# A change to a kernel

A Trainium2 kernel in Tile. Each change is traced through the code before it is run; then its result is given, and at the end why.

## The inputs

From the reference program:

~~~python
D_MODEL = 1024
BATCH = 1
SEQ = 1024
DEPTH = 1
N_META = 16
Q_BLOCK = 128
ATT_HEADS = 8
ATT_KV_HEADS = 2
HEAD_DIM = 64
ATT_W = ATT_HEADS * HEAD_DIM
KV_W = ATT_KV_HEADS * HEAD_DIM
IDX_HEADS = 8
IDX_DIM = 64
TOPK_MAX = 256
ROPE_THETA = 10000.0
CONV_W = D_MODEL // 2
CONV_K = 3
D_FF = 256 * ((8 * D_MODEL // 3 + 255) // 256)
LN_EPS = 1e-5
DEEPNORM_ALPHA = (2.0 * DEPTH) ** 0.25
DEEPNORM_BETA = (8.0 * DEPTH) ** -0.25
PROJ_WIDTHS = (ATT_W, KV_W, KV_W, IDX_HEADS * IDX_DIM, IDX_DIM, IDX_HEADS,
               CONV_W, CONV_W, CONV_W, D_MODEL, D_MODEL)
PROJ_W = sum(PROJ_WIDTHS)
kernel_name = "hybrid_dsa_shortconv_macaron_deepnorm"
_drawn_inputs = setup_inputs
def setup_inputs(seed: int = 0) -> dict:
    key = jax.random.key(seed)
    ks = jax.random.split(key, 20)
    f32 = jnp.float32
    def nrm(k, shape, fan_in, scale=1.0):
        return jax.random.normal(k, shape, f32) * (scale * fan_in ** -0.5)
    def gain(k):
        return 1.0 + 0.02 * jax.random.normal(k, (DEPTH, D_MODEL), f32)
    def bias(k):
        return 0.02 * jax.random.normal(k, (DEPTH, D_MODEL), f32)
    beta = DEEPNORM_BETA
    return {
        "x": jax.random.normal(ks[0], (BATCH, SEQ, D_MODEL), f32),
        "meta_tokens": jax.random.normal(ks[1], (N_META, D_MODEL), f32),
        "ffn1_w_gate": nrm(ks[2], (DEPTH, D_MODEL, D_FF), D_MODEL),
        "ffn1_w_up": nrm(ks[3], (DEPTH, D_MODEL, D_FF), D_MODEL),
        "ffn1_w_down": nrm(ks[4], (DEPTH, D_FF, D_MODEL), D_FF, beta),
        "ln1_g": gain(ks[5]),
        "ln1_b": bias(ks[6]),
        "w_in": nrm(ks[7], (DEPTH, D_MODEL, PROJ_W), D_MODEL),
        "conv_w": nrm(ks[8], (DEPTH, CONV_K, CONV_W), CONV_K),
        "w_att_out": nrm(ks[9], (DEPTH, ATT_W, D_MODEL), ATT_W, beta),
        "w_conv_out": nrm(ks[10], (DEPTH, CONV_W, D_MODEL), CONV_W, beta),
        "w_o": nrm(ks[11], (DEPTH, D_MODEL, D_MODEL), D_MODEL, beta),
        "ln2_g": gain(ks[12]),
        "ln2_b": bias(ks[13]),
        "ffn2_w_gate": nrm(ks[14], (DEPTH, D_MODEL, D_FF), D_MODEL),
        "ffn2_w_up": nrm(ks[15], (DEPTH, D_MODEL, D_FF), D_MODEL),
        "ffn2_w_down": nrm(ks[16], (DEPTH, D_FF, D_MODEL), D_FF, beta),
        "ln3_g": gain(ks[17]),
        "ln3_b": bias(ks[18]),
    }
def setup_inputs(seed=0):
    import zlib
    import numpy as np
    out = dict(_drawn_inputs(seed))
    spreads = {}
    factors = {'meta_tokens': 6.29,
     'w_att_out': 2.788,
     'ln2_g': 2.864,
     'ln2_b': 2.72,
     'ln3_g': 2.875,
     'ln3_b': 2.903}
    for name, (base, spread) in spreads.items():
        noise = np.random.default_rng([zlib.crc32(name.encode()), seed]).standard_normal(out[name].shape)
        drawn = base * np.exp(spread * noise) if base else spread * noise
        out[name] = __import__('jax').numpy.asarray(drawn.astype(out[name].dtype))
    for name, factor in factors.items():
        out[name] = (out[name] * factor).astype(out[name].dtype)
    return out
~~~

## The kernel

This version passes the check below. Parts that the changes do not touch are left out, as marked.

~~~python
from contextlib import ExitStack
from itertools import zip_longest
import numpy as np
import concourse.bass as bass
import concourse.tile as tile
from concourse import mybir
from concourse.masks import make_identity
from concourse._compat import with_exitstack
F32 = mybir.dt.float32
F32R = mybir.dt.float32r
I32 = mybir.dt.int32
BF16 = mybir.dt.bfloat16
AF = mybir.ActivationFunctionType
OP = mybir.AluOpType
PSUM = bass.MemoryType.PSUM
DRAM = bass.MemoryType.DRAM
D = 1024
KT = D // 128
SEQ = 1024
META = 16
L = SEQ + META
NT = SEQ // 128
DFF = 2816
FT = DFF // 128
TOPK = 256
BETWEEN = [" ", " ", " ", " ", " ", " ", "0011"]
GB_EARLY = "".join(BETWEEN).count("g")
LAG = 3
SHORT1, SHORT2 = 6, 6
LATE = 96
WO_EARLY = 7
SEARCH = [[7, 5, 3, 1], [6, 4, 2]]
ORDER = [0, 1, 2, 3, 4, 5, 6, 7]
THETA = 10000.0
EPS = 1e-5
ALPHA = 2.0 ** 0.25
HEADS = 8
ISCALE = 512.0 ** -0.5
NEG = -3.0e38
FAR = 1.0e30
O_Q, O_K, O_V, O_QI, O_KI, O_WI, O_U, O_B, O_C, O_GA, O_GB = (
    0, 512, 640, 768, 1280, 1344, 1352, 1864, 2376, 2888, 3912)
ALL = [(0, 346), (346, 346), (692, 348)]
REAL = [(16, 512), (528, 512)]
CONV = [(14, 342), (356, 342), (698, 342)]
TOKENS = [(0, META)] + [(META + 128 * i, 128) for i in range(NT)]
def key_chunks(i):
    n = META + 128 * (i + 1)
    if n < 256:
        return [(0, 256)]
    if n <= 512:
        return [(0, n)]
    if n <= 1024:
        return [(0, n // 2), (n // 2, n // 2)]
    return list(ALL)
def chunk_list(n, sizes):
    out, at = [], 0
    for s in sizes:
        out.append(list(range(at, at + s)))
        at += s
    assert at == n
    return out
class Slots:
    def __init__(self, raw, hi, lo):
        self.pools = raw, hi, lo
    def raw(self):
        return self.pools[0].tile([128, 1024], F32, name="raw")
    def hi(self, dt=F32R):
        return self.pools[1].tile([128, 1024], dt, name="hi")
    def lo(self):
        return self.pools[2].tile([128, 1024], F32R, name="lo")
class Block:
    def __init__(self, ctx, tc, a, dbg=None):
        self.ctx, self.tc, self.nc, self.a, self.dbg = ctx, tc, tc.nc, a, dbg or {}
        nc = self.nc
        base = ctx.enter_context(tc.tile_pool(name="base", bufs=1))
        self.xh = base.tile([128, KT, L], F32R, name="xh")
        self.xl = base.tile([128, KT, L], F32R, name="xl")
        self.ident = base.tile([128, 128], F32, name="ident")
        make_identity(nc, self.ident)
        self.eps = base.tile([128, 1], F32, name="eps")
        nc.vector.memset(self.eps, EPS)
        self.eps4 = base.tile([128, 1], F32, name="eps4")
        nc.vector.memset(self.eps4, 4.0 * EPS)
        self.small = ctx.enter_context(tc.tile_pool(name="small", bufs=4))
        self.wi = base.tile([128, NT, HEADS], F32, name="wi")
        self.cw = base.tile([128, 12], F32, name="cw")
        self.kept = base.tile([128, NT - 1], F32, name="kept")
        dram = ctx.enter_context(tc.tile_pool(name="dram", bufs=1, space=DRAM))
        self.h1 = dram.tile([SEQ, D], F32, name="h1")
        self.qs = dram.tile([128, HEADS, SEQ], F32, name="qs")
        self.qis = dram.tile([128, HEADS, SEQ], F32, name="qis")
        self.kh = dram.tile([64, 3, L], F32, name="kh")
        self.kl = dram.tile([64, 3, L], F32, name="kl")
        self.siga = dram.tile([KT, 128, SEQ], F32, name="siga")
        self.z = dram.tile([KT, 128, SEQ], F32, name="z")
        self.vd = dram.tile([128, 9, 2, 2, 64], F32, name="vd")
        self.hd = dram.tile([FT // 2, 7, 128, 1024], F32, name="hd")
    def pool(self, ctx, name, bufs=1, side="left"):
        return ctx.enter_context(self.tc.tile_pool(name=name, bufs=bufs, side=side, reuse_waits="tile"))
    def weights(self, ctx, raw, hi, lo):
        return Slots(*(self.pool(ctx, n, b, "right") for n, b in (("rawp", raw), ("hip", hi), ("lop", lo))))
    def weights_left(self, ctx, raw, hi, lo):
        return Slots(*(self.pool(ctx, n, b) for n, b in (("rawp", raw), ("hip", hi), ("lop", lo))))
    def banks(self, ctx, **tags):
        assert sum(tags.values()) <= 8
        self.bank_tags = tags
        self.psp = ctx.enter_context(self.tc.tile_pool(name="psp", bufs=1, space=PSUM, reuse_waits="tile"))
    def ps(self, name="ps"):
        return self.psp.tile([128, 512], F32, name=name, bufs=self.bank_tags[name])
    def split(self, hi, lo, src, lo_eng):
        self.nc.scalar.copy(hi, src)
        lo_eng.tensor_tensor(lo, src, hi.bitcast(F32), OP.subtract)
    def slab_load(self, w, col, kt=KT, m=128, slots=None):
        raw = (slots or self.slots).raw()[:, :kt * m].rearrange("p (k m) -> p k m", k=kt)
        self.nc.sync.dma_start(raw, w[:, col:col + m].rearrange("(k p) m -> p k m", p=128))
        return raw
    def slab(self, w, col, lo_eng, kt=KT, m=128, raw=None, slots=None):
        slots = slots or self.slots
        raw = self.slab_load(w, col, kt, m, slots) if raw is None else raw
        hi = slots.hi()[:, :kt * m].rearrange("p (k m) -> p k m", k=kt)
        lo = slots.lo()[:, :kt * m].rearrange("p (k m) -> p k m", k=kt)
        self.split(hi, lo, raw, lo_eng)
        return hi, lo
    def rows(self, w, row, lo_eng, pool, raw=None):
        raw = pool.tile([128, 1024], F32, name="dr", bufs=2) if raw is None else raw
        self.nc.sync.dma_start(raw, w[row:row + 128, :])
        hi = pool.tile([128, 1024], F32R, name="dh")
        lo = pool.tile([128, 1024], F32R, name="dl")
        self.split(hi, lo, raw, lo_eng)
        return hi, lo
    def mm3(self, out, wh, wl, xh, xl, start, stop):
        mm = self.nc.tensor.matmul
        mm(out, wh, xh, start=start, stop=False)
        mm(out, wh, xl, start=False, stop=False)
        mm(out, wl, xh, start=False, stop=stop)
    def project(self, w, o, n, kt=KT, x=None, tag="ps"):
        wh, wl = w
        xh, xl = x or (self.xh, self.xl)
        ps = self.ps(tag)
        m = wh.shape[2]
        for k in range(kt):
            self.mm3(ps[:m, :n], wh[:, k, :], wl[:, k, :], xh[:, k, o:o + n], xl[:, k, o:o + n],
                     k == 0, k == kt - 1)
        return ps
    def turn(self, src, p, hi, lo, tag):
        nc = self.nc
        ps = self.ps(tag)
        psv = ps.rearrange("q (j c) -> q j c", j=4)
        for j in range(4):
            nc.tensor.transpose(psv[:, j, :p], src[:, 128 * j:128 * j + 128], self.ident[:p, :p])
        nc.scalar.copy(hi, psv[:, :, :p])
        nc.vector.tensor_tensor(lo, psv[:, :, :p], hi.bitcast(F32), OP.subtract)
    def to_stream(self, y, col, p, tag="pt", halves=(0, 1)):
        for half in halves:
            hi, lo = (x[:, 4 * half:4 * half + 4, col:col + p] for x in (self.xh, self.xl))
            self.turn(y[:p, 512 * half:512 * half + 512], p, hi, lo, tag)
    def load_ln(self, tile, g, b):
        out = []
        for v in (g, b):
            t = tile()
            self.nc.sync.dma_start(t, v.to_broadcast([128, D]))
            out.append(t)
        return out
    def residual(self, yv, ps, first, total):
        nc = self.nc
        if first and total is None:
            nc.vector.scalar_tensor_tensor(yv, yv, ALPHA, ps, op0=OP.mult, op1=OP.add)
        elif first:
            nc.vector.scalar_tensor_tensor(yv, yv, ALPHA, ps, op0=OP.mult, op1=OP.add, accum_out=total)
        elif total is not None:
            nc.vector.scalar_tensor_tensor(yv, ps, 1.0, yv, op0=OP.mult, op1=OP.add, accum_out=total)
        else:
            nc.vector.tensor_tensor(yv, ps, yv, OP.add)
    def layer_norm(self, y, p, sums, gb, eng, junk, eps=None):
# ... lines 176 to 178 left out
        new = lambda n: self.small.tile([128, 1], F32, name=n, bufs=6)[:p]
# ... lines 180 to 188 left out
    def short_norm(self, y, p, sums, gb, junk, z, parts=1, dst=None, eps=None):
# ... lines 190 to 192 left out
        new = lambda n: self.small.tile([128, 1], F32, name=n, bufs=6)[:p]
# ... lines 194 to 204 left out
    def ffn(self, pools, y, tokens, cols, wg, wu, wd, ln, done, up=None, first=(None, None), ahead=None, hook=None,
# ... lines 206 to 208 left out
        chunks = chunk_list(FT, [1] + [2] * 9 + [3])
        hs, ws = {}, {}
        def gate_up(f):
            g = first[0] if f == 0 and first[0] else self.slab(wg, 128 * f, nc.vector)
            u = first[1] if f == 0 and first[1] else self.slab(wu, 128 * f, nc.vector, slots=up)
            hh = hpool.tile([128, L], F32R, name="hh")
            hl = hpool.tile([128, L], F32R, name="hl")
            for c, (o, n) in enumerate(cols):
# ... lines 217 to 220 left out
                s = hpool.tile([128, max(c[1] for c in cols)], F32, name="s", bufs=2)
# ... lines 222 to 230 left out
        def down(c):
            fs = chunks[c]
            last = c == len(chunks) - 1
            gb = self.load_ln(lambda: dpool.tile([128, D], F32, name="dr", bufs=2), *ln) if last else None
            later = []
            for t, (col, p) in enumerate(tokens):
                sums = self.small.tile([128, 2], F32, name="sums", bufs=6) if last else None
# ... lines 238 to 275 left out
        down(len(chunks) - 1)
    def chain(self, ps, stat, mov, start):
        mm = self.nc.tensor.matmul
        for j, ((wh, wl), (xh, xl)) in enumerate(zip(stat, mov)):
            mm(ps, wh, xh, start=start and j == 0, stop=False, skip_group_check=True)
            mm(ps, wh, xl, start=False, stop=False, skip_group_check=True)
            mm(ps, wl, xh, start=False, stop=j == len(stat) - 1, skip_group_check=True)
    def ring(self, up, n):
        return (self.slots, self.slots, up, up)[n % 4]
    def halves_gate_up(self, up, sp, X, wg, wu, hd, before):
        nc = self.nc
        V, P, S = nc.vector, nc.gpsimd, nc.scalar
        N = FT // 2
        count = [0]
        raws, sums, ops = {}, {}, {}
        mv = {n: [(h[:, k], l[:, k]) for k in range(4)] for n, (h, l) in X.items()}
        def load(j, w):
            if j < N:
                W = (wg, wu)[w]
                raws[j, w] = [self.slab_load(W, 128 * f, slots=p).rearrange("p k m -> p (k m)")
                              for f, p in ((j, self.slots), (j + N, up))]
        def group(names, srcs):
            slots = self.ring(up, count[0])
            count[0] += 1
            hi, lo = slots.hi(), slots.lo()
            n = 1024 // len(srcs)
            for i, src in enumerate(srcs):
                self.split(hi[:, n * i:n * i + n], lo[:, n * i:n * i + n], src, V)
            v = lambda x, i: x[:, 512 * i:512 * i + 512].rearrange("p (k m) -> p k m", k=4)
            for i, name in enumerate(names):
                ops[name] = [(v(hi, i)[:, k], v(lo, i)[:, k]) for k in range(4)]
        def first(j, w):
            if j < N:
                r1, r2 = raws[j, w]
                group([(j, w, "A11"), (j, w, "A12")], [r1])
                s = sums[j, w] = sp.tile([128, 1024], F32, name="ws")
                P.tensor_tensor(s[:, 512:], r2[:, :512], r2[:, 512:], OP.add)
                P.tensor_tensor(s[:, :512], s[:, 512:], r1[:, :512], OP.subtract)
                P.tensor_tensor(r2[:, :512], r1[:, :512], r2[:, :512], OP.subtract)
                P.tensor_tensor(r1[:, 512:], r1[:, 512:], s[:, :512], OP.subtract)
        def second(j, w):
            if j < N:
                group([(j, w, "S2"), (j, w, "S1")], [sums[j, w]])
        def third(j, w):
            group([(j, w, "S3"), (j, w, "A22")], [raws[j, w][1]])
        def fourth(j):
            group([(j, 0, "S4"), (j, 1, "S4")], [raws[j, w][0][:, 512:] for w in range(2)])
        for w in range(2):
            load(0, w)
        for w in range(2):
            first(0, w)
        for w in range(2):
            second(0, w)
        st = before()
        pair = {"P1": ("A11", "11"), "P2": ("A12", "21"), "P3": ("S4", "22"), "P4": ("A22", "T4"), "P5": ("S1", "T1"),
                "P6": ("S2", "T2"), "P7": ("S3", "T3")}
        bank = {}
        def product(j, w, n):
            a, x = pair[n]
            tag = {"P2": "b", "P5": "c", "P3": "c"}.get(n, "a")
            if n in ("P1", "P2", "P5"):
                bank[w, tag] = self.ps(tag)
            self.chain(bank[w, tag], ops.pop((j, w, a)), mv[x], n in ("P1", "P2", "P5"))
            return bank[w, tag]
        def hidden(j, h11, h12, h22, h21):
            def store(op, src):
                hl = self.hp.tile([128, 1024], F32R, name="hl")
                v = hl.rearrange("p (i b t) -> p i b t", i=2, b=2)
                sv = src.rearrange("p (i t) -> p i t", i=2)
                S.copy(v[:, :, 0], sv)
                V.tensor_tensor(v[:, :, 1], sv, v[:, :, 0].bitcast(F32), OP.subtract)
                nc.sync.dma_start(hd[j, op], hl.bitcast(F32))
            s2, s3, s4 = (st.tile([128, 512], F32, name="u") for _ in range(3))
            P.tensor_tensor(s3, h11, h12, OP.subtract)
            P.tensor_tensor(h12, h12, h22, OP.add)
            P.tensor_tensor(s2, h12, h11, OP.subtract)
            P.tensor_tensor(s4, h21, s2, OP.subtract)
            for op, src in ((0, h11), (6, s3), (3, h22), (4, h12), (5, s2), (1, h21), (2, s4)):
                store({0: 0, 6: 6, 3: 3, 4: 4, 5: 5, 1: 1, 2: 2}[op], src)
                yield
        pending = iter(())
        for j in range(N):
            for w in range(2):
                load(j + 1, w)
            h = lambda: st.tile([128, 512], F32, name="h")
            u = lambda: st.tile([128, 512], F32, name="u")
            h11 = h()
            S.copy(h11, product(j, 0, "P1"))
            V.tensor_tensor(h11, product(j, 0, "P2"), h11, OP.add)
            S.activation(h11, h11, AF.Silu)
            third(j, 0)
            next(pending, None)
            u11 = u()
            S.copy(u11, product(j, 1, "P1"))
            V.tensor_tensor(u11, product(j, 1, "P2"), u11, OP.add)
            P.tensor_tensor(h11, h11, u11, OP.mult)
            fourth(j)
            next(pending, None)
# ... lines 374 to 383 left out
            V.tensor_tensor(h22, product(j, 0, "P7"), h22, OP.add)
            S.activation(h22, h22, AF.Silu)
            next(pending, None)
            V.tensor_tensor(h12, product(j, 0, "P3"), h12, OP.add)
            S.activation(h12, h12, AF.Silu)
            next(pending, None)
            V.tensor_tensor(u22, product(j, 1, "P7"), u22, OP.add)
# ... lines 391 to 395 left out
            V.tensor_tensor(u12, product(j, 1, "P3"), u12, OP.add)
            P.tensor_tensor(h12, h12, u12, OP.mult)
            second(j + 1, 0)
            V.tensor_tensor(h21, h21, product(j, 1, "P4"), OP.mult)
            second(j + 1, 1)
            for _ in pending:
                pass
            pending = hidden(j, h11, h12, h22, h21)
        return pending
    def halves_down(self, up, sp, hd, wd, pending, pools, done):
        nc = self.nc
        V, P, S = nc.vector, nc.gpsimd, nc.scalar
        N = FT // 2
        chunks = chunk_list(N, [1] + [2] * ((N - 1) // 2))
        C = len(chunks)
        count = [2]
        ops = {}
        def place():
            n = (count[0] - 2) % 12
            count[0] += 1
            if n < 4:
                slots = self.ring(up, n + 2)
                return slots.hi(), slots.lo()
            return tuple(x.rearrange("p k c -> p (k c)")[:, 1024 * (n - 4):1024 * (n - 3)] for x in (self.xh, self.xl))
        def prepare(c):
            js = chunks[c]
            raws = []
            for j in js:
                r1, r2 = self.slots.raw(), up.raw()
                nc.sync.dma_start(r1, wd[128 * j:128 * j + 128, :])
                nc.sync.dma_start(r2, wd[128 * (j + N):128 * (j + N) + 128, :])
                s = sp.tile([128, 1024], F32, name="ws")
                P.tensor_tensor(s[:, 512:], r1[:, 512:], r1[:, :512], OP.subtract)
                P.tensor_tensor(r1[:, 512:], r2[:, 512:], r1[:, 512:], OP.subtract)
                P.tensor_tensor(s[:, :512], r2[:, 512:], s[:, 512:], OP.subtract)
                raws.append((r1, r2, s))
            yield
            for names, k in ((("B11", "T3"), 0), (("B21", "B22"), 1), (("T2", "T1"), 2)):
                for j, r in zip(js, raws):
                    hi, lo = place()
                    self.split(hi, lo, r[k], V)
                    for i, name in enumerate(names):
                        ops[j, name] = hi[:, 512 * i:512 * i + 512], lo[:, 512 * i:512 * i + 512]
                    if k == 1:
                        P.tensor_tensor(r[1][:, :512], r[1][:, :512], r[2][:, :512], OP.subtract)
                    yield
            hi, lo = place()
            for i, (j, r) in enumerate(zip(js, raws)):
                v = hi[:, 512 * i:512 * i + 512], lo[:, 512 * i:512 * i + 512]
                self.split(*v, r[1][:, :512], V)
                ops[j, "T4"] = v
            yield
        factors = {"P1": (0, "B11"), "P2": (1, "B21"), "P3": (2, "B22"), "P4": (3, "T4"), "P5": (4, "T1"), "P6": (5, "T2"),
                   "P7": (6, "T3")}
# ... lines 450 to 457 left out
        loaded, opened = [], {}
        def load(to):
            for at in range(len(loaded), min(to, len(todo))):
                c, ip, n, ii = todo[at]
                js = chunks[c]
                w = 128 * len(ii)
                pool = self.hp if at < 4 else opened["more"]
                t = pool.tile([128, 1024], F32R, name="hl")[:, :2 * w * len(js)]
                t = t.rearrange("p (j b t) -> p j b t", j=len(js), b=2)
                for e, j in enumerate(js):
                    src = hd[j, factors[n][0], :, 512 * ip:512 * ip + 512].rearrange("p (b t) -> p b t", b=2)
                    nc.sync.dma_start(t[:, e].bitcast(F32), src[:, :, 128 * ii[0]:128 * ii[0] + w])
                loaded.append(t)
# ... lines 471 to 476 left out
        y = [opened["y"].tile([128, D], F32, name=f"y{t}") for t in range(NT)]
        prep = prepare(1)
        sums, bank, seen, rest = {}, {}, {}, None
        for at, (c, ip, n, iis) in enumerate(todo):
# ... lines 481 to 487 left out
            for x, ii in enumerate(iis):
                if new:
                    bank[ii, tag] = self.ps(tag)
                ps = bank[ii, tag]
                self.chain(ps, [(h[:, e, 0, 128 * x:128 * x + 128], h[:, e, 1, 128 * x:128 * x + 128]) for e in range(len(js))],
                           [ops[j, factors[n][1]] for j in js], new)
                t = 2 * ip + ii + 4 * th
                yv = y[t][:, 512 * dh:512 * dh + 512]
                if (t, dh) not in seen:
                    S.copy(yv, ps)
                elif c == C - 1 and n in ("P2", "P7", "P3", "P4"):
                    if t not in sums:
                        sums[t] = self.small.tile([128, 2], F32, name="sums", bufs=6)
# ... lines 501 to 506 left out
            if 1 <= c <= 4 and n == "P1":
                rest = opened["r"].tile([128, D], F32, name="res")
# ... lines 509 to 513 left out
            if c + 1 < C:
                left = 2 if len(chunks[c + 1]) > 1 else 1
                if ip == 0:
                    if n in ("P1", "P6", "P7"):
                        next(prep)
                elif n in ("P1", "P6"):
                    next(prep)
                elif n in ("P7", "P3"):
                    next(prep)
                elif n == "P4":
                    for _ in prep:
                        pass
                    prep = prepare(c + 2) if c + 2 < C else None
    def constants(self, pool):
        nc = self.nc
        cwr = pool.tile([128, 1024], F32, name="dr", bufs=2)[:12, :128]
        nc.sync.dma_start(cwr, self.a["conv_w"][0].rearrange("j (k p) -> (j k) p", p=128))
        nc.sync.dma_start(self.kept, self.a["kept"])
        ps = self.ps("pt")
        nc.tensor.transpose(ps[:, :12], cwr, self.ident[:12, :12])
        nc.vector.tensor_copy(self.cw, ps[:, :12])
    def rope_slabs(self, w, parts, lo_eng, slots):
        nc = self.nc
        out = []
# ... lines 538 to 541 left out
        for col, n, slot in parts:
# ... lines 543 to 548 left out
    def rope(self, pool, pa, pb, o, n, eng):
        nc = self.nc
        cos, sin = self.cos[:, o:o + n], self.sin[:, o:o + n]
        t = [pool.tile([128, 512], F32, name=f"t{j}") for j in range(4)]
        for tj, ps, tab in ((t[0], pa, cos), (t[1], pb, sin), (t[2], pb, cos), (t[3], pa, sin)):
# ... lines 554 to 556 left out
        hi = [pool.tile([128, 512], F32R, name=f"rh{j}", bufs=2) for j in range(2)]
        lo = [pool.tile([128, 512], F32R, name=f"rl{j}", bufs=2) for j in range(2)]
# ... lines 559 to 561 left out
    def key_weights(self, w):
        nc = self.nc
        raw = self.slab_load(w, O_KI, m=72, slots=self.ext)
        (ah, al), (bh, bl) = ab = self.rope_slabs(w, [(O_K, 2, 1), (raw[:, :, :64], 1, 3)], nc.vector, self.slots)
        for x in (ah, al, bh, bl):
            nc.vector.memset(x[:, :, 0:32].bitcast(F32), 0.0)
        self.split(ah[:, :, 0:8], al[:, :, 0:8], raw[:, :, 64:], nc.vector)
        return ab
    def keys(self, pool, ab, begun):
        nc = self.nc
        wi_t = pool.tile([HEADS, L], F32, name="wi_t")
# ... lines 573 to 579 left out
        ps = self.ps("pt")
# ... lines 581 to 584 left out
    def values(self, pool, w):
        nc = self.nc
        vs = self.slab(w, O_V, nc.vector, slots=self.ext)
        v_t = pool.tile([128, L], F32, name="v_t")
# ... lines 589 to 591 left out
        for b in range(0, 9, 4):
# ... lines 593 to 600 left out
            vh = pool.tile([128, 512], F32R, name="rh0", bufs=2)
            vl = pool.tile([128, 512], F32R, name="rl0", bufs=2)
# ... lines 603 to 608 left out
    def queries(self, pool, w, col, dst, j, eng, slots):
        nc = self.nc
        ab = self.rope_slabs(w, [(col + 256 * j, 2, 0), (col + 256 * j + 128, 2, 2)], eng, slots)
        for o, n in REAL:
            pa = self.project(ab[0], o, n)
            pb = self.project(ab[1], o, n)
            got = self.rope(pool, pa, pb, o, n, eng)
            for b, src in enumerate(got):
                nc.sync.dma_start(
                    dst[32 * b:32 * b + 32, 4 * j:4 * j + 4, o - META:o - META + n].rearrange("r h t -> h r t"),
                    src[:, :n].bitcast(F32))
            yield
    def scores(self, pool, i):
        nc = self.nc
        q = pool.tile([128, HEADS, 128], F32R, name="qi", bufs=2)
        nc.gpsimd.dma_start(q, self.qis[:, :, 128 * i:128 * i + 128])
        sc = self.sc[i]
        for h in range(HEADS):
            for o, n in key_chunks(i):
# ... lines 628 to 631 left out
                r = pool.tile([128, 512], F32, name="relu", bufs=3)
# ... lines 633 to 641 left out
    def search(self, pool, tiles):
        nc = self.nc
        T = len(tiles)
        first = sum(SEARCH, []).index(tiles[0])
        kept = self.kept[:, first:first + T]
        new = lambda nm, dt=F32: pool.tile([128, T], dt, name=f"{nm}{tiles[0]}")
# ... lines 648 to 651 left out
        V = nc.vector
        def count(c):
            for j, i in enumerate(tiles):
                x = self.sc[i]
                junk = pool.tile([128, L], mybir.dt.uint8, name="junk", bufs=3)
                s = c if isinstance(c, float) else c[:, j:j + 1]
                V.tensor_scalar(junk[:, :x.shape[1]], x, s, None, op0=OP.is_ge, op1=OP.add,
                                accum_out=cnt[:, j:j + 1])
# ... lines 660 to 665 left out
        V.tensor_scalar(kap, kap, 1.0, None, op0=OP.add)
# ... lines 667 to 678 left out
    def keep(self, pool, i):
# ... lines 680 to 684 left out
        gt = pool.tile([128, L], BF16, name="gt")
        eq = pool.tile([128, L], BF16, name="eq")
        cg = self.small.tile([128, 1], F32, name="cg")
        nc.vector.tensor_scalar(gt[:, :n], x, thr, None, op0=OP.is_gt, op1=OP.add, accum_out=cg)
        nc.vector.tensor_scalar(eq[:, :n], x, thr, None, op0=OP.is_equal)
        rest = self.small.tile([128, 1], F32, name="rest")
# ... lines 691 to 695 left out
    def conv(self, pool, w, k, us=None):
        nc = self.nc
        P = nc.gpsimd
        u = pool.tile([128, SEQ + 2], F32, name="u")
# ... lines 700 to 704 left out
        for o, n in CONV:
            pc = self.project(cs, o, n)
            c = pool.tile([128, 342], F32, name="c", bufs=2)
# ... lines 708 to 710 left out
        acc = pool.tile([128, SEQ], F32, name="acc")
        tap = pool.tile([128, SEQ], F32, name="tap")
# ... lines 713 to 718 left out
        b = pool.tile([128, SEQ], F32, name="tap")
# ... lines 720 to 724 left out
    def conv_out(self, pool, w, m):
# ... lines 726 to 728 left out
        for o, n in REAL:
            s = pool.tile([128, 512], F32, name="sig", bufs=2)
# ... lines 731 to 738 left out
        for s, (o, n) in zip(sg, REAL):
            py = self.project(ws, o - META, n, kt=4, x=(self.yh, self.yl))
            c = pool.tile([128, 512], F32, name="yc", bufs=2)
# ... lines 742 to 744 left out
    def gate(self, pool, w, col, dst):
        nc = self.nc
        gs = self.slab(w, col, nc.gpsimd)
        for o, n in REAL:
            pg = self.project(gs, o, n)
            s = pool.tile([128, 512], F32, name="gate", bufs=2)
            nc.scalar.copy(s, pg)
            nc.sync.dma_start(dst[:, o - META:o - META + n], s)
    def causal(self):
        nc = self.nc
        m = self.mask[0]
        nc.gpsimd.memset(m, 0.0)
        nc.gpsimd.affine_select(out=m, in_=m, pattern=[[-1, 256]], compare_op=OP.is_ge, fill=-FAR, base=META,
                                channel_multiplier=1)
    def attend(self, pool, i, g):
        nc = self.nc
        chunks = key_chunks(i)
        n = sum(c[1] for c in chunks)
        q = pool.tile([128, 4, 128], F32R, name="q", bufs=2)
        nc.gpsimd.dma_start(q, self.qs[:, 4 * g:4 * g + 4, 128 * i:128 * i + 128])
        rs = self.small.tile([128, 4], F32, name="rs")
        ps_ = []
        for r in range(4):
            p = pool.tile([128, L], F32, name="p", bufs=6)
            mx = self.small.tile([128, 3], F32, name="mx", bufs=6)
# ... lines 770 to 776 left out
            if len(chunks) > 1:
                low = self.small.tile([128, 1], F32, name="low", bufs=6)
# ... lines 779 to 783 left out
        ri = self.small.tile([128, 4], F32, name="ri")
# ... lines 785 to 791 left out
        ready = []
        def add():
            kb, th, tl, out = ready.pop(0)
            v = self.vs[:th.shape[0], kb, g].rearrange("p h d -> p (h d)")
            nc.tensor.matmul(out, v, th, start=kb == 0, stop=False)
            nc.tensor.matmul(out, v, tl, start=False, stop=kb == i + 1)
        for kb in range(i + 2):
# ... lines 799 to 803 left out
            parts = [pool.tile([128, 512], F32R, name=nm, bufs=3)[:kw, :4 * m] for nm in ("th", "tl")]
# ... lines 805 to 811 left out
        low = pool.tile([128, 512], F32, name="low")
# ... lines 813 to 818 left out
    def merge(self, pool, m):
        nc = self.nc
        w = self.a["w_att_out"][0]
        raw = self.slots.raw()[:, :512].rearrange("p (r m) -> p r m", r=4)
# ... lines 823 to 825 left out
        hi = self.slots.hi()[:, :512].rearrange("p (r m) -> p r m", r=4)
        lo = self.slots.lo()[:, :512].rearrange("p (r m) -> p r m", r=4)
        self.split(hi, lo, raw, nc.gpsimd)
        s = pool.tile([128, SEQ], F32, name="sa", bufs=3)
        z = pool.tile([128, SEQ], F32, name="zz", bufs=3)
# ... lines 831 to 842 left out
    def wo_rows(self, pool, n):
        for k in range(len(self.wo), n):
            eng = self.nc.vector if k > 0 else self.nc.gpsimd
            self.wo.append(self.rows(self.a["w_o"][0], 128 * k, eng, pool, self.slots.raw()))
    def flush(self):
        if self.late:
            self.late()
        self.late = None
    def mixer(self, early, banks, wo1, stop=None):
# ... lines 852 to 854 left out
        with ExitStack() as mx:
            mp = self.pool(mx, "mix")
            self.mask = [mp.tile([128, sum(c[1] for c in key_chunks(i))], BF16, name=f"mask{i}") for i in range(NT)]
            with ExitStack() as ab:
                sp = self.pool(ab, "scp")
                self.sc = [None] + [sp.tile([128, META + 128 * (i + 1)], F32, name=f"sc{i}") for i in range(1, NT)]
                with ExitStack() as pa:
                    rp = self.pool(pa, "rp")
                    pa.push(banks.pop_all())
                    self.cos = rp.tile([128, L], F32, name="cos")
                    self.sin = rp.tile([128, L], F32, name="sin")
# ... lines 866 to 868 left out
                    self.ki1 = rp.tile([128, L], F32R, name="ki1")
                    self.ki2 = rp.tile([128, L], F32R, name="ki2")
# ... lines 871 to 880 left out
                    def gate_conv():
                        m = next(early_gates)
                        self.gate(rp, w, O_GB + 128 * m, self.z[m])
# ... lines 884 to 897 left out
                self.k1 = kp.tile([128, 2, L], F32R, name="k1")
                self.k2 = kp.tile([128, 2, L], F32R, name="k2")
                self.vs = kp.tile([128, 9, 2, 2, 64], F32R, name="vs")
                with ExitStack() as pb:
                    cp = self.pool(pb, "cp")
                    self.banks(pb, ps=8)
                    self.yh, self.yl = (ap.tile([128, 4, SEQ], F32R, name=n) for n in ("ah", "al"))
# ... lines 905 to 918 left out
                    self.ones = cp.tile([128, 1], BF16, name="ones")
# ... lines 920 to 922 left out
            if "mask" in self.dbg:
                with self.tc.tile_pool(name="dbgp", bufs=1) as dp:
                    for i in range(NT):
                        n = self.mask[i].shape[1]
                        m32 = dp.tile([128, L], F32, name="m32")
                        nc.vector.tensor_copy(m32[:, :n], self.mask[i])
                        nc.sync.dma_start(self.dbg["mask"][i, :, :n], m32[:, :n])
            with ExitStack() as px:
                xp = self.pool(px, "xp")
                self.banks(px, sc=2, pt=3, po=1, ps=2)
                self.ah, self.al = (ap.tile([128, 4, SEQ], F32R, name=n) for n in ("ah", "al"))
# ... lines 934 to 951 left out
    def run(self, stop=None):
        nc, tc, a = self.nc, self.tc, self.a
        V, P = nc.vector, nc.gpsimd
        late, early, wo1, banks = ExitStack(), ExitStack(), ExitStack(), ExitStack()
        self.slots = self.weights(late, 2, 2, 2)
        self.ext = self.weights(early, 1, 2, 2)
        self.banks(banks, ps=3, acc=3, pt=2)
        with ExitStack() as c1:
# ... lines 960 to 963 left out
            for t, (col, p) in enumerate(TOKENS):
                yt = yp.tile([128, D], F32, name=f"y{t}")
# ... lines 966 to 976 left out
            meta = [dp.tile([128, 32 + META], F32R, name=f"hm{j}", bufs=1) for j in range(3)]
            for hm in meta:
                nc.gpsimd.memset(hm.bitcast(F32), 0.0)
            def done(t, sums, gb):
                col, p = TOKENS[t]
                junk = self.ext.hi(F32)
                if t < SHORT1:
                    self.layer_norm(y[t], p, sums, gb, (P if t % 4 == 2 else V, P), junk)
                else:
                    self.short_norm(y[t], p, sums, gb, junk, self.ext.lo().bitcast(F32))
                if t:
                    nc.sync.dma_start(self.h1[128 * (t - 1):128 * t, :], y[t])
                yield
                self.to_stream(y[t], col, p)
            def ahead():
                self.kw = self.key_weights(a["w_in"][0])
                self.begun = {}
            def rest(later):
                for c, x, t, tag in ((0, 0, None, "ps"), (0, 1, 6, "ps"), (1, 0, 7, "ps"), (1, 1, 8, "acc")):
                    self.begun[c, x] = self.project(self.kw[x], *ALL[c], tag=tag)
                    if t:
                        next(later[t], None)
# ... lines 999 to 1008 left out
        wg, wu, wd = a["ffn2_w_gate"][0], a["ffn2_w_up"][0], a["ffn2_w_down"][0]
        with ExitStack() as c2:
            ys = ExitStack()
            yp = self.pool(ys, "f2y", 1, "right")
            with ExitStack() as c3:
# ... lines 1014 to 1017 left out
                for t in range(NT):
                    yt = yp.tile([128, D], F32, name=f"y{t}")
                    nc.sync.dma_start(yt, self.h1[128 * t:128 * t + 128, :])
                    y.append(yt)
                gb = self.load_ln(lambda: wp.tile([128, D], F32, name="gb", bufs=2), a["ln2_g"], a["ln2_b"])
                def done2(t, sums):
                    junk = wp.tile([128, D], BF16, name="junk", bufs=1)
                    if t < SHORT2:
                        self.layer_norm(y[t], 128, sums, gb, (P if t % 4 == 2 else V, P), junk)
                    else:
                        self.short_norm(y[t], 128, sums, gb, junk, wp.tile([128, D], F32, name="z", bufs=1))
# ... lines 1029 to 1038 left out
                later = []
                for t, (col, p) in enumerate(real):
                    sums = self.small.tile([128, 2], F32, name="sums", bufs=6)
# ... lines 1042 to 1057 left out
            with ExitStack() as c4:
# ... lines 1059 to 1061 left out
                with ExitStack() as c5:
# ... lines 1063 to 1065 left out
                    X = {"11": [x[:, 0:4, o1:o1 + 512] for x in st1], "21": [x[:, 4:8, o1:o1 + 512] for x in st1],
                         "22": [x[:, 4:8, o2:o2 + 512] for x in st1], "T1": [x[:, 0:4, o2:o2 + 512] for x in st1]}
                    for n in ("T2", "T3", "T4"):
                        X[n] = [tp.tile([128, 4, 512], F32R, name=f"{n}{x}") for x in "hl"]
                    st = ExitStack()
                    def before():
                        for g in later[NT - 2:]:
                            next(g, None)
                        for t in range(NT // 2):
                            for n, src in (("T1", y[t][:, :512]), ("T2", y[t + 4][:, 512:]), ("T3", y[t + 4][:, :512]),
                                           ("T4", y[t][:, 512:])):
                                hi, lo = (x[:, :, 128 * t:128 * t + 128] for x in X[n])
                                self.turn(src, 128, hi, lo, "c")
                        self.show("x3")
                        ys.close()
                        self.hp = self.pool(hps, "f2hl", 4, "right")
                        pool = self.pool(st, "f2h", 5, "right")
                        return pool
                    pending = self.halves_gate_up(up, sp, X, wg, wu, self.hd, before)
                def pools():
                    st.close()
                    more = {"y": self.pool(c4, "f2y2"), "more": self.pool(c4, "f2more", 6)}
                    more["r"] = self.pool(c4, "f2r", 1)
                    self.lnp = self.pool(c4, "f2ln", 1)
                    more["gb"] = self.load_ln(lambda: self.lnp.tile([128, D], F32, name="gb", bufs=2), a["ln3_g"], a["ln3_b"])
                    self.gb3 = more["gb"]
                    return more
                def done3(t, y, sums):
                    junk = self.lnp.tile([128, D], BF16, name="junk")
                    dst = a["out"][0, 128 * t:128 * t + 128, :]
                    if t not in (3, 7):
                        self.layer_norm(y, 128, sums, self.gb3, (V, P), junk, self.eps4)
                        nc.sync.dma_start(dst, y)
                    else:
                        z = self.lnp.tile([128, D], F32, name="z")
                        self.short_norm(y, 128, sums, self.gb3, junk, z, 1 if t < 7 else 2, dst, self.eps4)
                self.halves_down(up, sp, self.hd, wd, pending, pools, done3)
                hps.close()
        late.close()
    def show(self, name):
        if name in self.dbg:
            self.nc.sync.dma_start(self.dbg[name][0], self.xh.bitcast(F32))
            self.nc.sync.dma_start(self.dbg[name][1], self.xl.bitcast(F32))
@with_exitstack
def block_kernel(ctx: ExitStack, tc: tile.TileContext, a, dbg=None, stop=None):
    Block(ctx, tc, a, dbg).run(stop)
_INS = ["x", "meta_tokens", "ffn1_w_gate", "ffn1_w_up", "ffn1_w_down", "ln1_g", "ln1_b", "w_in", "conv_w",
        "w_att_out", "w_conv_out", "w_o", "ln2_g", "ln2_b", "ffn2_w_gate", "ffn2_w_up", "ffn2_w_down",
        "ln3_g", "ln3_b"]
def tables():
    inv = (THETA ** (-np.arange(32) / 32.0)).astype(np.float32)
    ang = np.arange(L, dtype=np.float32)[:, None] * inv[None, :]
    cos = np.tile(np.cos(ang).astype(np.float32).T, (4, 1))
    sin = np.tile(np.sin(ang).astype(np.float32).T, (4, 1))
    pos = META + np.arange(SEQ).reshape(NT, 128).T
    kept = np.minimum(TOPK, pos + 1).astype(np.float32)[:, sum(SEARCH, [])]
    return {"rope_cos": np.ascontiguousarray(cos), "rope_sin": np.ascontiguousarray(sin),
            "kept": np.ascontiguousarray(kept)}
def kernel(**inputs):
# ... lines 1125 to 1130 left out
    for name, v in given.items():
        arrays[f"in_{name}_dram"] = v
        a[name] = nc.dram_tensor(f"in_{name}_dram", v.shape, mybir.dt.from_np(v.dtype), kind="ExternalInput").ap()
    a["out"] = nc.dram_tensor("out_0_dram", (1, SEQ, D), F32, kind="ExternalOutput").ap()
# ... lines 1135 to 1139 left out
~~~

## The check

Each version is built for the chip and then run in the instruction-level simulator with its race detector on. The run must end, and the outputs must be finite and agree with the reference within bounds. A version can fail by a data race, a semaphore race, a deadlock, NaN or inf, wrong values, a read of memory that it has not written, or a refusal by the build. The simulator fills memory that was never written with NaN and refuses most reads of bytes that still belong to an earlier tile. Tile gives a tile its slot at its first write; tiles of one tag take their slots in the order in which the code first writes them, while other ready work may be reordered; a deadlock over slots is found when the kernel is built.

## Change 1, to the kernel above

~~~diff
--- before.py
+++ after.py
@@ -282,18 +282,17 @@
             mm(ps, wl, xh, start=False, stop=j == len(stat) - 1, skip_group_check=True)
     def ring(self, up, n):
         return (self.slots, self.slots, up, up)[n % 4]
-    def halves_gate_up(self, up, sp, X, wg, wu, hd, before):
+    def halves_gate_up(self, wg, wu, hd):
         nc = self.nc
         V, P, S = nc.vector, nc.gpsimd, nc.scalar
         N = FT // 2
         count = [0]
         raws, sums, ops = {}, {}, {}
-        mv = {n: [(h[:, k], l[:, k]) for k in range(4)] for n, (h, l) in X.items()}
-        def load(j, w):
+        def load(j, w, parts=(0, 1)):
             if j < N:
-                W = (wg, wu)[w]
-                raws[j, w] = [self.slab_load(W, 128 * f, slots=p).rearrange("p k m -> p (k m)")
-                              for f, p in ((j, self.slots), (j + N, up))]
+                for x in parts:
+                    raw = self.slab_load((wg, wu)[w], 128 * (j + N * x), slots=(self.slots, up)[x])
+                    raws.setdefault((j, w), []).append(raw.rearrange("p k m -> p (k m)"))
         def group(names, srcs):
             slots = self.ring(up, count[0])
             count[0] += 1
@@ -306,8 +305,11 @@
                 ops[name] = [(v(hi, i)[:, k], v(lo, i)[:, k]) for k in range(4)]
         def first(j, w):
             if j < N:
+                group([(j, w, "A11"), (j, w, "A12")], [raws[j, w][0]])
+                add(j, w)
+        def add(j, w):
+            if j < N:
                 r1, r2 = raws[j, w]
-                group([(j, w, "A11"), (j, w, "A12")], [r1])
                 s = sums[j, w] = sp.tile([128, 1024], F32, name="ws")
                 P.tensor_tensor(s[:, 512:], r2[:, :512], r2[:, 512:], OP.add)
                 P.tensor_tensor(s[:, :512], s[:, 512:], r1[:, :512], OP.subtract)
@@ -320,13 +322,6 @@
             group([(j, w, "S3"), (j, w, "A22")], [raws[j, w][1]])
         def fourth(j):
             group([(j, 0, "S4"), (j, 1, "S4")], [raws[j, w][0][:, 512:] for w in range(2)])
-        for w in range(2):
-            load(0, w)
-        for w in range(2):
-            first(0, w)
-        for w in range(2):
-            second(0, w)
-        st = before()
         pair = {"P1": ("A11", "11"), "P2": ("A12", "21"), "P3": ("S4", "22"), "P4": ("A22", "T4"), "P5": ("S1", "T1"),
                 "P6": ("S2", "T2"), "P7": ("S3", "T3")}
         bank = {}
@@ -337,6 +332,18 @@
                 bank[w, tag] = self.ps(tag)
             self.chain(bank[w, tag], ops.pop((j, w, a)), mv[x], n in ("P1", "P2", "P5"))
             return bank[w, tag]
+        up = None
+        for w in range(2):
+            load(0, w, (0,))
+            group([(0, w, "A11"), (0, w, "A12")], [raws[0, w][0]])
+        up, sp, X = yield
+        mv = {n: [(h[:, k], l[:, k]) for k in range(4)] for n, (h, l) in X.items()}
+        for w in range(2):
+            load(0, w, (1,))
+            add(0, w)
+            second(0, w)
+        begun = {(w, n): product(0, w, n) for w in range(2) for n in ("P1", "P2")}
+        st = yield
         def hidden(j, h11, h12, h22, h21):
             def store(op, src):
                 hl = self.hp.tile([128, 1024], F32R, name="hl")
@@ -344,15 +351,21 @@
                 sv = src.rearrange("p (i t) -> p i t", i=2)
                 S.copy(v[:, :, 0], sv)
                 V.tensor_tensor(v[:, :, 1], sv, v[:, :, 0].bitcast(F32), OP.subtract)
-                nc.sync.dma_start(hd[j, op], hl.bitcast(F32))
+                return lambda: nc.scalar.dma_start(hd[j, op], hl.bitcast(F32))
             s2, s3, s4 = (st.tile([128, 512], F32, name="u") for _ in range(3))
             P.tensor_tensor(s3, h11, h12, OP.subtract)
             P.tensor_tensor(h12, h12, h22, OP.add)
             P.tensor_tensor(s2, h12, h11, OP.subtract)
             P.tensor_tensor(s4, h21, s2, OP.subtract)
+            ready = None
             for op, src in ((0, h11), (6, s3), (3, h22), (4, h12), (5, s2), (1, h21), (2, s4)):
-                store({0: 0, 6: 6, 3: 3, 4: 4, 5: 5, 1: 1, 2: 2}[op], src)
+                made = store(op, src)
+                if ready:
+                    ready()
+                ready = made
                 yield
+            ready()
+        got = lambda j, w, n: begun.pop((w, n), None) if j == 0 else product(j, w, n)
         pending = iter(())
         for j in range(N):
             for w in range(2):
@@ -360,14 +373,14 @@
             h = lambda: st.tile([128, 512], F32, name="h")
             u = lambda: st.tile([128, 512], F32, name="u")
             h11 = h()
-            S.copy(h11, product(j, 0, "P1"))
-            V.tensor_tensor(h11, product(j, 0, "P2"), h11, OP.add)
+            S.copy(h11, got(j, 0, "P1"))
+            V.tensor_tensor(h11, got(j, 0, "P2"), h11, OP.add)
             S.activation(h11, h11, AF.Silu)
             third(j, 0)
             next(pending, None)
             u11 = u()
-            S.copy(u11, product(j, 1, "P1"))
-            V.tensor_tensor(u11, product(j, 1, "P2"), u11, OP.add)
+            S.copy(u11, got(j, 1, "P1"))
+            V.tensor_tensor(u11, got(j, 1, "P2"), u11, OP.add)
             P.tensor_tensor(h11, h11, u11, OP.mult)
             fourth(j)
             next(pending, None)
@@ -401,12 +414,12 @@
             for _ in pending:
                 pass
             pending = hidden(j, h11, h12, h22, h21)
-        return pending
+        yield pending
     def halves_down(self, up, sp, hd, wd, pending, pools, done):
         nc = self.nc
         V, P, S = nc.vector, nc.gpsimd, nc.scalar
         N = FT // 2
-        chunks = chunk_list(N, [1] + [2] * ((N - 1) // 2))
+        chunks = chunk_list(N, [2] * (N // 2 - 1) + [3])
         C = len(chunks)
         count = [2]
         ops = {}
@@ -439,9 +452,10 @@
                     if k == 1:
                         P.tensor_tensor(r[1][:, :512], r[1][:, :512], r[2][:, :512], OP.subtract)
                     yield
-            hi, lo = place()
             for i, (j, r) in enumerate(zip(js, raws)):
-                v = hi[:, 512 * i:512 * i + 512], lo[:, 512 * i:512 * i + 512]
+                if i % 2 == 0:
+                    hi, lo = place()
+                v = tuple(x[:, 512 * (i % 2):512 * (i % 2) + 512] for x in (hi, lo))
                 self.split(*v, r[1][:, :512], V)
                 ops[j, "T4"] = v
             yield
@@ -461,13 +475,17 @@
                 c, ip, n, ii = todo[at]
                 js = chunks[c]
                 w = 128 * len(ii)
-                pool = self.hp if at < 4 else opened["more"]
-                t = pool.tile([128, 1024], F32R, name="hl")[:, :2 * w * len(js)]
-                t = t.rearrange("p (j b t) -> p j b t", j=len(js), b=2)
-                for e, j in enumerate(js):
-                    src = hd[j, factors[n][0], :, 512 * ip:512 * ip + 512].rearrange("p (b t) -> p b t", b=2)
-                    nc.sync.dma_start(t[:, e].bitcast(F32), src[:, :, 128 * ii[0]:128 * ii[0] + w])
-                loaded.append(t)
+                got = []
+                for e in range(0, len(js), 2):
+                    pool = self.hp if len(loaded) < 4 else opened["more"]
+                    two = js[e:e + 2]
+                    t = pool.tile([128, 1024], F32R, name="hl")[:, :2 * w * len(two)]
+                    t = t.rearrange("p (j b t) -> p j b t", j=len(two), b=2)
+                    for x, j in enumerate(two):
+                        src = hd[j, factors[n][0], :, 512 * ip:512 * ip + 512].rearrange("p (b t) -> p b t", b=2)
+                        nc.sync.dma_start(t[:, x].bitcast(F32), src[:, :, 128 * ii[0]:128 * ii[0] + w])
+                        got.append(t[:, x])
+                loaded.append(got)
         for _ in prepare(0):
             pass
         load(4)
@@ -489,7 +507,7 @@
                 if new:
                     bank[ii, tag] = self.ps(tag)
                 ps = bank[ii, tag]
-                self.chain(ps, [(h[:, e, 0, 128 * x:128 * x + 128], h[:, e, 1, 128 * x:128 * x + 128]) for e in range(len(js))],
+                self.chain(ps, [(v[:, 0, 128 * x:128 * x + 128], v[:, 1, 128 * x:128 * x + 128]) for v in h],
                            [ops[j, factors[n][1]] for j in js], new)
                 t = 2 * ip + ii + 4 * th
                 yv = y[t][:, 512 * dh:512 * dh + 512]
@@ -512,15 +530,9 @@
                 t = 2 * (c - 1) + ip
                 V.scalar_tensor_tensor(y[t], rest, 2.0 * ALPHA, y[t], op0=OP.mult, op1=OP.add)
             if c + 1 < C:
-                left = 2 if len(chunks[c + 1]) > 1 else 1
-                if ip == 0:
-                    if n in ("P1", "P6", "P7"):
-                        next(prep)
-                elif n in ("P1", "P6"):
+                if n in (("P1", "P2", "P5", "P3"), ("P1", "P6", "P7", "P3"))[ip]:
                     next(prep)
-                elif n in ("P7", "P3"):
-                    next(prep)
-                elif n == "P4":
+                if (ip, n) == (1, "P4"):
                     for _ in prep:
                         pass
                     prep = prepare(c + 2) if c + 2 < C else None
@@ -1036,6 +1048,8 @@
                         eng.tensor_tensor(x12, x22, x12, OP.subtract)
                         eng.tensor_tensor(x22, x22, x11, OP.subtract)
                         eng.tensor_tensor(x21, x21, x22, OP.subtract)
+                gate_up = self.halves_gate_up(wg, wu, self.hd)
+                next(gate_up)
                 later = []
                 for t, (col, p) in enumerate(real):
                     sums = self.small.tile([128, 2], F32, name="sums", bufs=6)
@@ -1068,20 +1082,17 @@
                     for n in ("T2", "T3", "T4"):
                         X[n] = [tp.tile([128, 4, 512], F32R, name=f"{n}{x}") for x in "hl"]
                     st = ExitStack()
-                    def before():
-                        for g in later[NT - 2:]:
-                            next(g, None)
-                        for t in range(NT // 2):
-                            for n, src in (("T1", y[t][:, :512]), ("T2", y[t + 4][:, 512:]), ("T3", y[t + 4][:, :512]),
-                                           ("T4", y[t][:, 512:])):
-                                hi, lo = (x[:, :, 128 * t:128 * t + 128] for x in X[n])
-                                self.turn(src, 128, hi, lo, "c")
-                        self.show("x3")
-                        ys.close()
-                        self.hp = self.pool(hps, "f2hl", 4, "right")
-                        pool = self.pool(st, "f2h", 5, "right")
-                        return pool
-                    pending = self.halves_gate_up(up, sp, X, wg, wu, self.hd, before)
+                    gate_up.send((up, sp, X))
+                    for g in later[NT - 2:]:
+                        next(g, None)
+                    for t in range(NT // 2):
+                        for n, src in (("T1", y[t][:, :512]), ("T2", y[t + 4][:, 512:]), ("T3", y[t + 4][:, :512]),
+                                       ("T4", y[t][:, 512:])):
+                            self.turn(src, 128, *(x[:, :, 128 * t:128 * t + 128] for x in X[n]), "c")
+                    self.show("x3")
+                    ys.close()
+                    self.hp = self.pool(hps, "f2hl", 4, "right")
+                    pending = gate_up.send(self.pool(st, "f2h", 5, "right"))
                 def pools():
                     st.close()
                     more = {"y": self.pool(c4, "f2y2"), "more": self.pool(c4, "f2more", 6)}
~~~

### Trace

1. The diff in order.
- `halves_gate_up` becomes a generator with two hand-over yields. `load` takes `parts`, and `first` is divided into group plus `add`.
- The preamble now takes only the two `self.slots` raws and groups 0 and 1 before the first yield. `up`, `sp` and `X` arrive by `send`.
- P1 and P2 of j = 0 are issued early into banks "a" and "b" and kept in `begun`.
- `hidden` defers each store by one step and issues it on the scalar queue.
- `halves_down` chunks become `[2]*4 + [3]`, T4 takes one place per two j, and `load` makes a list of views from one or two "hl" tiles.
- The `next(prep)` schedule changes.
- `run` calls `next(gate_up)` in c3, then sends twice in c5.

2. Are the names bound before use in the generator? `up = None` precedes the first `load(0, w, (0,))`, whose tuple selects `self.slots`. Groups 0 and 1 go through `ring` with n = 0, 1, again `self.slots`. Groups 2 and 3 come after `up, sp, X = yield`. `mv` is set before `product`. The names hold.

3. Does the new order of j = 0 change values? `group([... "A11"], [raws[0, w][0]])` reads r1 whole before `add` overwrites `r1[:, 512:]`. `second` reads `sums[0, w]` after its three writes. Ring numbers stay 0, 1 for A and 2, 3 for S. The values are the same.

4. Do the early P1 and P2 read finished columns? They read `st1` at `o1:o1 + 512`. What follows is `later[NT - 2:]`, tiles 6 and 7, and the T1 turns into `o2`. The definitions of `o1`, `o2` and the hidden loop are left out; nothing printed places tiles 6 and 7 in the `o1` half.

5. Can the early banks starve? Tag "a" already had P1 of both w alive together. The count of "b" is left out. With one bank, w = 1's P2 waits for the vector add of w = 0's P2, which depends only on P1, P2 and the `h` tile. The turns use "c" and are free to go first, so no cycle arises.

6. Is the deferred store complete? There are seven ops and six in-loop `ready()` calls, with the final `ready()` after the last yield. `for _ in pending: pass` reaches it for j = 0..9. The consumer for j = 10 is left out. A scalar-queue DMA from SBUF to DRAM is an allowed HWDGE transfer, and Tile tracks hl and hd. At most two of four hl tiles are held by the delay.

7. Chunks: N = 11, `[2,2,2,2,3]` sums to 11 and C = 5. A two-j `prepare` yields 1 + 6 + 1 = 8 times. The new schedule calls `next` four times per ip, eight in all, so no StopIteration arises. The three-j chunk yields 1 + 9 + 2-place T4 as one = 11: eight by `next`, and three in the loop at (1, "P4").

8. Does `place()` overwrite live operands? Twelve places exist. Chunk c < 4 starts at 7c; chunk 4 starts at 28 and uses 28..38. Place 5 of the next chunk falls on place 0 of the current one (B11, T3 of its first j). It is written at the seventh `next`, after P7 of ip 1, when P1 and P7 are done. Place 6 falls on the second B11/T3 after P3. For chunk 4, places 7..10 fall on chunk 3's places 2..5 during P4 and leave its T4 at place 6 alone. With P4 last in ip 1 (the `todo` lines are left out), these overwrites are harmless.

9. The residual: `1 <= c <= 4` now includes the last chunk, adding to y[6] and y[7]. The condition between the DMA and the add is left out, so whether it precedes the `accum_out` sums of y[7] cannot be settled here.

10. How many raw tiles does the three-j chunk need? `prepare(4)` runs `r1, r2 = self.slots.raw(), up.raw()` for j = 8, 9, 10. `self.slots = self.weights(late, 2, 2, 2)` gives two raw slots. Hence r1 of j = 10 waits for r1 of j = 8. Its last read is the k = 0 split, at place 28, 28 % 12 = 4, a slice of xh/xl. That split depends on nothing of j = 10, so it can be scheduled ahead. This wait ends.

11. What of r2? The count for `up` is left out, but two is what its use shows: gate_up keeps `raws[j, 0][1]` and `raws[j, 1][1]`, and two-j chunks keep two. With two, r2 of j = 10 waits for the last read of r2 of j = 8. That read is in the T4 loop, `self.split(*v, r[1][:, :512], V)` with i = 0, because r2 must survive through `r[1][:, :512] - r[2][:, :512]`.

12. Where does that T4 go? Places in chunk 4: k = 0 takes 28, 29, 30; k = 1 takes 31, 32, 33; k = 2 takes 34, 35, 36; T4 takes 37 and 38. Modulo 12, place 36 is n = 0 and place 37 is n = 1. `self.ring(up, n + 2)` gives ring 2 and ring 3, both `up`. So both take the tag "hi" of `up` (and "lo"), 36 before 37.

13. Follow the waits.
- Place 36 is first written by the split of `s` of j = 10.
- That `s` needs `P.tensor_tensor(s[:, :512], r2[:, 512:], ...)`, hence r2 of j = 10 loaded.
- The load needs the slot of r2 of j = 8.
- The slot needs the T4 split of j = 8, which first writes place 37.
- Tiles of one tag are first written in code order, so 37 comes after 36.

The circle is closed, and reordering other work cannot open it. With only one `up` raw slot it closes already in chunk 1, whose places 12 and 13 are also n = 0 and 1. Three or more slots would avoid it.

14. Did the old chunks escape this? Starts were 0, 4, 11, 18, 25, 32 with at most two j, so two raws were enough. The third j in one chunk is new.

15. Weighing: the generator rewrite, the banks, the place overlaps and the yield counts hold as far as printed. The residual in the last chunk is open and would show only after a completed run. The slot cycle in `prepare(4)` is met first, at the build, if `up` has two raw slots as the surrounding use indicates. The forecast is a deadlock over slots.

Verdict before the run: it deadlocks (chance of passing: 17 in 100).

### Result

The version deadlocked.

~~~text
DeadlockException: Deadlock detected!
Tile raw_18331 (needed by I-18333, InstDMACopy from kernel.py::439) is waiting for a slot of tag 'raw' (without tag= or offset=, a tile's tag is its name) of pool 'rawp' (bufs=2); all of that tag's slots are held by raw_18315, raw_18323.
Tile hl_18584 (needed by I-18585, InstDMACopy from kernel.py::486) is waiting for a slot of tag 'hl' (without tag= or offset=, a tile's tag is its name) of pool 'f2more' (bufs=6); all of that tag's slots are held by hl_18497, hl_18519, hl_18538, hl_18541, hl_18563, hl_18581.
If the tiles on a line above must be live at the same time, raise bufs= for their tag or give some of them another tag.
  line 1146, in kernel: with _tile.TileContext(nc) as tc:
~~~

## Trying a fix

Steps 10 to 13 found it: `raw_18331`, wanted by the load I-18333, is `r2` of j = 10 in `up`'s `rawp` (bufs=2), held by `raw_18315` and `raw_18323`. The `f2more` wait follows. That one tile needs a slot free before T4; `self.slots` has it.

~~~diff
--- before.py
+++ after.py
@@ -435,5 +435,5 @@
             raws = []
             for j in js:
-                r1, r2 = self.slots.raw(), up.raw()
+                r1, r2 = self.slots.raw(), (up if len(raws) < 2 else self.slots).raw()
                 nc.sync.dma_start(r1, wd[128 * j:128 * j + 128, :])
                 nc.sync.dma_start(r2, wd[128 * (j + N):128 * (j + N) + 128, :])
~~~

With the third pair in `self.slots`, its two tiles take the slots of `r1` of j = 8 and 9, which end at the splits into places 28 and 29, in xh/xl. Place 36 then no longer waits on place 37. Places, yields and pool sizes stay as they were. The main risk is a hidden second fault: the residual add to `y[7]` in the last chunk, whose condition is left out. A pass is more likely than not. Chance of passing: 76 in 100.

The patched version gave wrong values.

~~~text
output 0 (1, 1024, 1024): relative error 7.654e-02 (under 2e-2 is asked for); farthest at (0, 985, 354): 3.5366158485412598 for 0.731544017791748
~~~

### A second try, on top of the first

The slot deadlock is gone; a fault it hid now shows. The output is off at token 985, in tile 7. The change makes C 5, so c = 4 is the last chunk while `1 <= c <= 4` still adds the residual there. `todo` carries `iis` per entry, and the left-out lines likely divide ip = 1 of the last chunk into ii = 0 and ii = 1. Each product name then comes twice, and `t = 2 * (c - 1) + ip` gives 7 both times: `y[7]` gets `2.0 * ALPHA * rest` twice, a rough fit to the error's size. A repair must load and add once per ip, before tile 7 is normalised. A test of `iis[0] == 0` gives that for whole and divided entries.

~~~diff
--- before.py
+++ after.py
@@ -523,5 +523,5 @@
                 if c == C - 1 and n == ("P3", "P4")[th] and (th or n == "P3"):
                     done(t, y[t], sums[t])
-            if 1 <= c <= 4 and n == "P1":
+            if 1 <= c <= 4 and n == "P1" and iis[0] == 0:
                 rest = opened["r"].tile([128, D], F32, name="res")
                 t = 2 * (c - 1) + ip
@@ -529,5 +529,6 @@
             if 1 <= c <= 4 and n == "P5":
                 t = 2 * (c - 1) + ip
-                V.scalar_tensor_tensor(y[t], rest, 2.0 * ALPHA, y[t], op0=OP.mult, op1=OP.add)
+                if iis[0] == 0:
+                    V.scalar_tensor_tensor(y[t], rest, 2.0 * ALPHA, y[t], op0=OP.mult, op1=OP.add)
             if c + 1 < C:
                 if n in (("P1", "P2", "P5", "P3"), ("P1", "P6", "P7", "P3"))[ip]:
~~~

Each ip of chunks 1 to 4 then loads and adds its residual once, in the entry that holds ii = 0; for a divided ip the entry for ii = 1 skips both. No tile, place or yield is added. The risk is that the division of `todo` and the condition above the add are left out: if entries are not divided so, the guard changes nothing and the error stays. The size and place of the error favour a pass. Chance of passing: 80 in 100.

The patched version passed the check.

The patched version passed; it was not run on a chip. The first patch cures the slot cycle. The division of `todo` stays a guess at left-out lines, but the second patch changes something only where `iis[0]` is not 0, so its pass bears out that such entries repeated the residual. The condition above the add is not left out, as that try says: the second diff prints it, `if 1 <= c <= 4 and n == "P5":`. The two guards were not tested apart; as the fault is told, the repeated add does the harm, so the guard on the load may not be needed. Nothing of the change is given up: the `[3]` chunk stays. The third `r2` shares `self.slots` with the `r1` tiles, so its load waits for the first split of j = 9.

## Why change 1 failed

The rule is the stated Tile one: tiles of one tag are first written in code order, so a slot cannot be freed by an operation whose own first write comes, in its tag's order, behind a write that needs that slot. Before the change no chunk had more than two j.

The second rule: an update tied to a product name runs once per entry. Before, C was 6, so c = 4 was not the last chunk.

On a chip. The build stops while the instructions are being ordered, so no program exists and nothing reaches a chip.

The trace in hindsight. The forecast was right, and by the real cause: steps 12 and 13 decided it. One detail is false: step 3 says that `sums[0, w]` gets three writes, but `add` writes `s` only twice, at `s[:, 512:]` and `s[:, :512]`, and its other two operations write `r2` and `r1`; the conclusion of step 3 stands. Step 11 guessed the raw count of `up`, since it is left out; bufs=2 in the message confirms it. Step 5 takes the worst case, one bank, for the unprinted count of "b"; the patched version keeps that code and builds. Step 9 doubted the right lines but asked about the order before `accum_out`; the error in tile 7 after the first patch and the pass of the second together point to a second addition to `y[7]`. Steps 4 and 8 lean on left-out lines.

To carry over. When a chunk or group in a software-pipelined loop grows, count, for each tag, the tiles it holds at once against the slots, then check whether the last read that frees one writes a tile that comes later, in its own tag's order, than one needing the waiting load. Then check which updates guarded by a chunk number now fall in the last chunk, and how often they run there.
